# A change to a kernel

A Trainium2 kernel in Tile. Each change is traced through the code before it is run; then its result is given, and at the end why.

## The inputs

From the reference program:

~~~python
D_MODEL = 1024
BATCH = 1
SEQ = 1024
DEPTH = 2
HEAD_DIM = 64
N_HEADS = D_MODEL // HEAD_DIM
D_FF = 4 * D_MODEL
DECAY_LORA = 64
AAA_LORA = 64
GATE_LORA = 160
N_SHIFT_MIX = 6
BLOCK_Q = 128
N_A_LAYERS = DEPTH // 2
N_B_LAYERS = DEPTH - N_A_LAYERS
NORM_EPS = 1e-6
GN_EPS = 64e-5
kernel_name = "rwkv7_fox_yoco_hybrid"
_drawn_inputs = setup_inputs
def setup_inputs(seed: int = 0) -> dict:
    key = jax.random.key(seed)
    ks = iter(jax.random.split(key, 40))
    D, H, N, F = D_MODEL, N_HEADS, HEAD_DIM, D_FF
    nA, nB = N_A_LAYERS, N_B_LAYERS
    nrm = lambda shape, s: s * jax.random.normal(next(ks), shape, jnp.float32)
    gain = lambda shape: 1.0 + nrm(shape, 0.05)
    decay_base = jnp.linspace(-6.5, -1.5, D, dtype=jnp.float32)
    inp = {}
    inp["x"] = jax.random.normal(next(ks), (BATCH, SEQ, D), jnp.float32)
    inp["rwkv_norm_g"] = gain((nA, D))
    inp["rwkv_mu"] = jax.random.uniform(next(ks), (nA, N_SHIFT_MIX, D), jnp.float32)
    inp["rwkv_w_rkv"] = nrm((nA, 3, D, D), D ** -0.5)
    inp["rwkv_w0"] = decay_base[None] + nrm((nA, D), 0.1)
    inp["rwkv_w1"] = nrm((nA, D, DECAY_LORA), D ** -0.5)
    inp["rwkv_w2"] = nrm((nA, DECAY_LORA, D), 0.1 * DECAY_LORA ** -0.5)
    inp["rwkv_a0"] = nrm((nA, D), 0.1)
    inp["rwkv_a1"] = nrm((nA, D, AAA_LORA), D ** -0.5)
    inp["rwkv_a2"] = nrm((nA, AAA_LORA, D), 0.1 * AAA_LORA ** -0.5)
    inp["rwkv_g1"] = nrm((nA, D, GATE_LORA), D ** -0.5)
    inp["rwkv_g2"] = nrm((nA, GATE_LORA, D), GATE_LORA ** -0.5)
    inp["rwkv_k_k"] = 0.85 + nrm((nA, D), 0.05)
    inp["rwkv_k_a"] = 1.0 + nrm((nA, D), 0.05)
    inp["rwkv_r_k"] = nrm((nA, H, N), 0.1)
    inp["rwkv_lnx_w"] = gain((nA, D))
    inp["rwkv_lnx_b"] = nrm((nA, D), 0.02)
    inp["rwkv_w_o"] = nrm((nA, D, D), 0.5 * D ** -0.5)
    inp["kv_norm_g"] = gain((D,))
    inp["kv_w"] = nrm((D, 2 * D + H), D ** -0.5)
    inp["kv_f_bias"] = jax.random.uniform(next(ks), (H,), jnp.float32, 0.5, 3.0)
    inp["k_norm_g"] = gain((H, N))
    inp["attn_norm_g"] = gain((nB, D))
    inp["attn_w_q"] = nrm((nB, D, D), D ** -0.5)
    inp["q_norm_g"] = gain((nB, H, N))
    inp["attn_w_o"] = nrm((nB, D, D), 0.5 * D ** -0.5)
    inp["mlp_norm_g"] = gain((DEPTH, D))
    inp["mlp_w_in"] = nrm((DEPTH, D, F), D ** -0.5)
    inp["mlp_w_out"] = nrm((DEPTH, F, D), 0.5 * F ** -0.5)
    return inp
def setup_inputs(seed=0):
    import zlib
    import numpy as np
    out = dict(_drawn_inputs(seed))
    spreads = {}
    factors = {'rwkv_w1': 8.0,
     'rwkv_w2': 8.0,
     'rwkv_a0': 4.564,
     'rwkv_a1': 4.69,
     'rwkv_a2': 4.699,
     'rwkv_k_k': 4.335,
     'rwkv_k_a': 3.537,
     'rwkv_lnx_w': 4.108,
     'rwkv_lnx_b': 8.0,
     'kv_norm_g': 4.897,
     'k_norm_g': 8.0,
     'attn_norm_g': 8.0,
     'q_norm_g': 8.0}
    for name, (base, spread) in spreads.items():
        noise = np.random.default_rng([zlib.crc32(name.encode()), seed]).standard_normal(out[name].shape)
        drawn = base * np.exp(spread * noise) if base else spread * noise
        out[name] = __import__('jax').numpy.asarray(drawn.astype(out[name].dtype))
    for name, factor in factors.items():
        out[name] = (out[name] * factor).astype(out[name].dtype)
    return out
~~~

## The kernel

This version passes the check below. Parts that the changes do not touch are left out, as marked.

~~~python
import math
from contextlib import ExitStack, nullcontext
import concourse.bass as bass
import concourse.tile as tile
from concourse import mybir
from concourse.masks import make_identity
F32 = mybir.dt.float32
F32R = mybir.dt.float32r
AF = mybir.ActivationFunctionType
ALU = mybir.AluOpType
AX = mybir.AxisListType
PSUM = bass.MemoryType.PSUM
DRAM = bass.MemoryType.DRAM
P = 128
T = 1024
D = 1024
H = 16
N = 64
NK = D // P
C = 64
NCH = T // C
HC = NCH // 2
# ... lines 23 to 32 left out
HALF = [slice(0, 64), slice(64, 128)]
ENG = {
    "m0": {"n0": "spss", "n1": "vvvvvvvv", "r": "vsvssvssssssssss", "Bh": "ssssssss", "Bl": "ppppvpvv", "t1":
        "vvvv", "t2": "vvvv", "t3": "vvvv", "t4": "vpvp", "T1h": "psps", "T1l": "vpvp", "T2h": "ssss", "T2l": "vvvv",
        "T3h": "svsv", "T3l": "vpvp", "T4h": "ssss", "T4l": "ppvv", "B22h": "ssvs", "B22l": "vpvp", "wh":
        "sssvsssssvssss", "wl": "pppppvppvpppvv", "wf": "vvvvvvvp"},
    "m1": {"n0": "vvvv", "n1": "vvvvvvvv", "r": "vssvssssssssssss", "Bh": "pvspssss", "Bl": "vpvvvppv", "t1":
        "vpvv", "t2": "vvvv", "t3": "pvpv", "t4": "pvvv", "T1h": "ssss", "T1l": "pppp", "T2h": "ssss", "T2l": "vvvv",
        "T3h": "vvss", "T3l": "vvvv", "T4h": "ssss", "T4l": "vpvv", "B22h": "sssp", "B22l": "pvpp", "wh":
        "ssssssssvvvvvp", "wl": "pppvpvvpvvvvpv", "wf": "ppppvvvv"},
    "q": {"n0": "vvvv", "n1": "vvsvvvvv", "r": "ssssssssssssssss", "Bh": "vvvvvvvv", "Bl": "vpvpvpvp", "t1": "ppvv",
        "t2": "vvvv", "t3": "vpvv", "t4": "vvvv", "T1h": "ssss", "T1l": "pppp", "T2h": "ssss", "T2l": "vpvv", "T3h":
        "spvv", "T3l": "vpvp", "T4h": "ssss", "T4l": "vpvp", "B22h": "vsss", "B22l": "vvpp", "wh": "spspsssssssvss",
        "wl": "vpvpvpvvvvpvpv", "wf": "pvvvvpvv", "wg": "ssssssssssssssss"},
}
class K:
    pass
def engine(k, e):
    return {"v": k.nc.vector, "s": k.nc.scalar, "p": k.nc.gpsimd}[e]
def copy_on(k, e, out, x):
    (k.nc.scalar.copy if e == "s" else engine(k, e).tensor_copy)(out, x)
def scale_on(k, e, out, x, col):
    if e == "s":
# ... lines 56 to 72 stand in the diff
    k.ident = cp.tile([P, P], F32, name="ident")
    make_identity(nc, k.ident)
# ... lines 75 to 81 stand in the diff
    vec = lambda ap: ap.rearrange("(c p) -> c p", p=P)
    heads = lambda ap: ap.rearrange("h (e f) -> (h e f)", f=1)
    groups = [[("rwkv_norm_g", vec(a["rwkv_norm_g"][0])),
               ([f"mu{j}" for j in range(6)], a["rwkv_mu"][0].rearrange("j (c p) -> (j c) p", p=P))],
              [("a0", vec(a["rwkv_a0"][0])), ("k_k", vec(a["rwkv_k_k"][0])),
               ("k_a", vec(a["rwkv_k_a"][0])), ("r_k", vec(heads(a["rwkv_r_k"][0]))),
               ("kv_norm_g", vec(a["kv_norm_g"])), ("attn_norm_g", vec(a["attn_norm_g"][0])),
               ("k_norm_g", vec(heads(a["k_norm_g"]))), ("q_norm_g", vec(heads(a["q_norm_g"][0]))),
               ("mlp_norm_g0", vec(a["mlp_norm_g"][0])), ("mlp_norm_g1", vec(a["mlp_norm_g"][1]))]]
    for g, group in list(enumerate(groups))[which:which + 1]:
        rows = pool.tile([P, P], F32, tag="rows", name="rows")
        names = []
        for name, ap in group:
            new = name if isinstance(name, list) else [name]
# ... lines 96 to 114 stand in the diff
    nc.gpsimd.dma_start(k.f_bias, a["kv_f_bias"].rearrange("(h o) -> h o", o=1))
    def derive(name, src, mul, add):
        t = k.const.tile([P, NK], F32, name="c_" + name)
        nc.vector.tensor_scalar(t, k.col[src], mul, add, op0=ALU.mult, op1=ALU.add)
        k.col[name] = t
    derive("k_a1", "k_a", -0.5, 1.0)
    derive("k_ah", "k_a", 0.5, 0.0)
    derive("k_kh", "k_k", 0.5, 0.0)
    derive("a0h", "a0", 0.5, 0.0)
    derive("q_norm_g8", "q_norm_g", 0.125, 0.0)
def rwkv_keep(k):
    cp, dr = k.const, k.dram
# ... lines 127 to 129 left out
    k.d_vb = dr.tile([T, D], F32, name="d_vb")
# ... lines 131 to 136 left out
def prep_pools(k, prep, a, lp):
# ... lines 138 to 156 left out
def head_sums(k, xs):
    sums = k.psB.tile([P, HC, 2], F32, tag="psB", name="sums")
    for c in range(HC):
        k.nc.tensor.matmul(sums[:, c], flat(xs[c // 4][:, 2 * (c % 4):2 * (c % 4) + 2]), k.heads, start=True, stop=True)
    return sums
def beside(copy, dst, sums):
    for h, hs in enumerate(HALF):
        for c in range(2):
            copy(dst[hs, c::2], sums[HALF[c], :, h])
def prep_unit(k, p, hf, pool, kt, lora):
    nc, w = k.nc, k.pw
    cc = slice(HC * hf, HC * hf + HC)
    col = {n: a[:, p:p + 1] for n, a in k.col.items()}
# ... lines 170 to 172 left out
    a = lora_a(k, lora, p, hf)
    kt = kt[:, 512 * hf:512 * hf + 512].rearrange("p (c t) -> p c t", t=C)
    L = k.psA.tile(H3, F32, tag="psA", name="L")
# ... lines 176 to 179 left out
    nc.scalar.activation(E[:, :, 1:C + 1], L, AF.Exp, scale=-0.5 * EXPH)
    Em = tl("Em")
    nc.scalar.activation(Em, L, AF.Exp, scale=0.5 * EXPH)
# ... lines 183 to 187 left out
    nc.scalar.activation(sq, kt, AF.Square, scale=col["k_k"])
    nc.vector.scalar_tensor_tensor(KK, kt, col["k_k"], E[:, :, 0:C], op0=ALU.mult, op1=ALU.mult)
    nc.sync.dma_start(k.d_KR[cc, :, p, 0].rearrange("c q t -> q c t"), KK)
    nc.vector.tensor_tensor(Em, kt, Em, op=ALU.mult)
    nc.vector.tensor_scalar(BK[:, :, 0, :], a, 1.0, col["k_kh"], op0=ALU.add, op1=ALU.mult)
    nc.vector.tensor_tensor(BK[:, :, 0, :], Em, BK[:, :, 0, :], op=ALU.mult)
    nc.scalar.activation(a, a, AF.Identity, scale=col["k_ah"], bias=col["k_a1"])
    nc.vector.tensor_tensor(BK[:, :, 1, :], Em, a, op=ALU.mult)
# ... lines 196 to 199 left out
def prep_pair(k, p, units):
# ... lines 201 to 204 left out
    np_ = [k.psA.tile([P, HC, C], F32, tag="psA", name="np_") for _ in HALF]
    for c in range(NCH):
        for h, hs in enumerate(HALF):
            _, KK, BK = units[c // HC]
# ... lines 209 to 220 left out
def prep_receptance(k, p, hf, pool):
# ... lines 222 to 228 left out
    kt = pool.tile([P, HC, C], F32, tag=v, name="kr", bufs=n)
# ... lines 230 to 241 left out
def prep_inverse(k, b):
# ... lines 243 to 245 left out
    ones = Tb.rearrange("p g t m -> p g (t m)")
    nc.gpsimd.memset(ones, 0.0)
    nc.gpsimd.memset(ones[:, :, 0:1024:33], 1.0)
    for j in range(31):
        n, m = 31 - j, j + 1
        S = [P, 2, n, m]
# ... lines 252 to 259 left out
def rec_pools(k, ctx, a):
    nc, tc = k.nc, k.tc
    k.rc = ctx.enter_context(tc.tile_pool(name="rc", bufs=1, reuse_waits="tile"))
    k.rw = ctx.enter_context(tc.tile_pool(name="rw", bufs=2, reuse_waits="tile"))
    k.rw1 = ctx.enter_context(tc.tile_pool(name="rw1", bufs=1, reuse_waits="tile"))
    k.rzz = ctx.enter_context(tc.tile_pool(name="rzz", bufs=2, reuse_waits="tile"))
# ... lines 266 to 268 left out
    k.psA = ctx.enter_context(tc.tile_pool(name="rpA", bufs=3, space=PSUM, reuse_waits="tile"))
# ... lines 270 to 279 left out
    for half in range(2):
# ... lines 281 to 292 left out
    def matmul(self, *args, **kw):
        return self.tc.keep_in_program_order(self.tc.nc.tensor.matmul(*args, **kw))
    def transpose(self, *args):
        return self.tc.keep_in_program_order(self.tc.nc.tensor.transpose(*args))
# ... lines 297 to 334 left out
    aps = [k.psA.tile([P, 4, 2, C], F32, tag="psA", name="ap") for _ in HALF]
# ... lines 336 to 340 left out
def rec_turn(k, s, p4):
    tp = k.psA.tile([P, 4, P], F32, tag="psA", name="tp")
# ... lines 343 to 349 left out
    op = k.psA.tile([P, NK // 2, 32], F32, tag="psA", name="op")
# ... lines 351 to 360 left out
    op2 = k.psA.tile([P, NK // 2, 32], F32, tag="psA", name="op2")
# ... lines 362 to 429 left out
    nc.vector.tensor_tensor(Y, Y, rs.unsqueeze(2).broadcast_to(S3), op=ALU.mult)
# ... lines 431 to 438 left out
    zp = k.psA.tile([P, NK, C], F32, tag="psA", name="zp")
# ... lines 440 to 445 left out
def stage_recurrence(k, a, tile_of, gates):
    nc, tc = k.nc, k.tc
    with ExitStack() as ctx:
# ... lines 449 to 471 left out
        ss = k.rc.tile([P, NK], F32, name="ssx")
        def squares():
            while late:
                tt, zl = late.pop(0)
                tc.keep_in_program_order(nc.scalar.activation(zl.rearrange("p a b -> p (a b)"), xt[tt], AF.Square,
                                                              accum_out=ss[:, tt:tt + 1]))
# ... lines 478 to 500 left out
        def gate(s):
            c = s["c"]
            if c % 2 == 0:
                zs.append([k.rzz.tile([P, NK, P], F32R, tag=t, name=t) for t in ("zh", "zl")])
# ... lines 505 to 586 left out
        raw = first_half(k, xt, k.col["mlp_norm_g0"], "spss", "vsvssvss", k.rz, lambda i: [hn[i]],
                         lambda: k.psA.tile([P, 512], F32, tag="psA", name="tp"))
        def last_row(junk, pool):
            ss = pool.tile([P, 1], F32, name="ss")
# ... lines 591 to 598 left out
def split(k, pool, src, shape, hi_eng, lo_eng, tag="", dst=None):
# ... lines 600 to 609 left out
    lo_eng.tensor_tensor(lo, src, hi.bitcast(F32), op=ALU.subtract)
    return hi, lo
def load_w(k, ap, shape, q=None, hi_eng=None, lo_eng=None, gain=None):
    nc = k.nc
    raw = k.wp.tile([P, 1024], F32, tag="raw", name="raw", bufs=k.rawb)
    n = 1
    for d in shape[1:]:
        n *= d
    part = shape[0]
    def view(t):
        v = t[:part, :n]
        return v.rearrange("p (a b) -> p a b", b=shape[2]) if len(shape) == 3 else v
    (q or nc.sync).dma_start(view(raw), ap)
    hi = k.wp.tile([P, 1024], F32R, tag="whi", name="whi")
    lo = k.wp.tile([P, 1024], F32R, tag="wlo", name="wlo")
    if gain is not None:
        for j in range(shape[1]):
            nc.scalar.mul(view(hi)[:, j], view(raw)[:, j], gain[:, j:j + 1])
            nc.vector.scalar_tensor_tensor(view(lo)[:, j], view(raw)[:, j], gain[:, j:j + 1],
                                           view(hi)[:, j].bitcast(F32), op0=ALU.mult, op1=ALU.subtract)
# ... lines 630 to 638 left out
def row_squares(k, x, junk, ss):
    with k.tc.high_priority(offset=PRIO):
        k.nc.scalar.activation(junk, x, AF.Square, accum_out=ss)
def rows_rstd(k, pool, ss, rstd):
    with k.tc.high_priority(offset=PRIO):
        k.nc.vector.tensor_tensor(ss[:, 0], ss[:, 0], ss[:, 1], op=ALU.add)
        rsqrt_small(k, pool, rstd, ss[:, 0], 1.0 / D, 1e-6, tag="r")
def norm_T(k, ps_tile, xt, emit, tile_of, eng, half):
    hts = []
    for i in range(4 * half, 4 * half + 4):
        h = tile_of(i)
        with nullcontext() if half else k.tc.high_priority(offset=PRIO):
            for j, t in enumerate(h):
                n = D // len(h)
                scale_on(k, eng[i % 4], t, xt[i][:, j * n:j * n + n], k.rstd[i])
        hts.append(h)
    for kt in range(NK):
        tp = ps_tile()
        for j, h in enumerate(hts):
            h, c = h[kt * len(h) // NK], kt % (NK // len(h)) * P
            k.pe.transpose(tp[:, j * P:j * P + P], h[:, c:c + P], k.ident)
        emit(kt, half, tp)
def cols_of(pair, s):
    return pair[0][..., s], pair[1][..., s]
def proj_pairs(k, ps, xs, w, emit, lo_eng):
    nc = k.nc
    wv = w.rearrange("(k p) e -> p k e", p=P)
    G = w.shape[1] // 256
# ... lines 667 to 669 left out
    for g in range(G):
        pcs, nxt = nxt, pieces(g + 1) if g + 1 < G else None
        o = [[ps.tile([P, 512], F32, tag="mm", name="mm") for _ in range(2)] for _ in range(2)]
        for i, e in [(i, e) for i in range(NK) for e in range(2)] if g in (0, G - 1) else \
                [(i, e) for e in range(2) for i in range(NK)]:
            hi, lo = pcs[i // 4]
            es = slice(e * P, e * P + P)
            for wt, part in ((hi, 0), (hi, 1), (lo, 0)):
                for half in range(2):
                    nc.tensor.matmul(o[e][half], wt[:, i % 4, es], xs[i][part][:, 512 * half:512 * half + 512],
                                     start=i == 0 and wt is hi and part == 0, stop=i == NK - 1 and wt is lo)
            if i == NK - 1:
                emit(2 * g + e, o[e])
def proj_tokens(k, bank, xs, w, emit, lo_eng):
    wv = w.rearrange("(k p) e -> p k e", p=P)
    G, B = w.shape[1] // 256, T // 256
    for g in range(G):
        pcs = [load_w(k, wv[:, 4 * q:4 * q + 4, 256 * g:256 * g + 256], [P, 4, 256], lo_eng=lo_eng) for q in range(2)]
        os_ = [bank().rearrange("p (j e) -> p j e", j=2) for _ in range(B)]
        for i, b in [(i, b) for i in range(NK) for b in range(B)] if g in (0, G - 1) else \
                [(i, b) for b in range(B) for i in range(NK)]:
            o, (xh, xl), (wh, wl) = os_[b], xs[i], (t[:, i % 4] for t in pcs[i // 4])
            for j in range(2):
                ts = slice((2 * b + j) * P, (2 * b + j + 1) * P)
                for n, (x, y) in enumerate(((xh, wh), (xh, wl), (xl, wh))):
                    k.nc.tensor.matmul(o[:, j], x[:, ts], y, start=j == 0 and i == 0 and n == 0,
# ... lines 696 to 731 stand in the diff
    with ExitStack() as ctx, ExitStack() as prep:
        hp = ctx.enter_context(tc.tile_pool(name="a_h", bufs=1, reuse_waits="tile"))
        hT = [hp.tile([P, T + 1], F32, name=f"hT{i}") for i in range(NK)]
        k.wp = ctx.enter_context(tc.tile_pool(name="a_w", bufs=3, reuse_waits="tile"))
        k.rawb = 2
        mp = ctx.enter_context(tc.tile_pool(name="a_mix", bufs=8, reuse_waits="tile"))
        tp_ = ctx.enter_context(tc.tile_pool(name="a_t", bufs=2, reuse_waits="tile"))
        ps = ctx.enter_context(tc.tile_pool(name="a_ps", bufs=4, space=PSUM, reuse_waits="tile"))
# ... lines 740 to 747 stand in the diff
            with tc.high_priority(offset=PRIO):
                for i in range(NK):
                    t = tp_.tile([P, T], F32, tag="t", name="t")
                    nc.scalar.mul(t, hT[i][:, 1:T + 1], mu1[:, i:i + 1])
                    nc.vector.scalar_tensor_tensor(t, hT[i][:, 0:T], mu[:, i:i + 1], t, op0=ALU.mult, op1=ALU.add)
# ... lines 753 to 759 stand in the diff
        def tick():
            if live:
                with tc.high_priority(offset=PRIO):
                    prep_pair(k, *live.pop(0))
        def emit_k(e, o):
            kt = tp_.tile([P, T], F32, tag="o", name="kt", bufs=3)
            for hf in range(2):
                nc.scalar.copy(kt[:, 512 * hf:512 * hf + 512], o[hf])
            if e % 2 == 0:
                lora_w(k, lora, e // 2)
            units = []
            for hf in range(2):
                units.append(prep_unit(k, e, hf, tp_, kt, lora))
                tick()
            live.append((e, units))
        proj_pairs(k, ps, xk, wr[1], emit_k, nc.vector)
# ... lines 776 to 781 left out
        with tc.high_priority(offset=GP):
            loads = [prep_receptance(k, 0, hf, tp_) for hf in range(2)]
        def emit_r(e, o):
            with tc.high_priority(offset=PRIO):
                kr = []
                for hf in range(2):
                    kr.append(receptance(k, e, hf, o[hf], *loads.pop(0)))
                    if e + 1 < NK:
                        loads.append(prep_receptance(k, e + 1, hf, tp_))
                nc.scalar.copy(k.bon[:, :, 2 * e:2 * e + 2], head_sums(k, kr))
            if e == 1:
                prep_inverse(k, 0)
        proj_pairs(k, ps, xr, wr[0], emit_r, nc.vector)
        prep_inverse(k, 1)
        xv = mix(3)
        lnb = k.pi.tile([P, D], F32, name="lnb")
        nc.sync.dma_start(lnb, a["rwkv_lnx_b"].broadcast_to([P, D]))
        def emit_v(g, b, o):
            tv = tp_.tile([P, 2, 256], F32, tag="v", name="tv", bufs=3)
            nc.scalar.copy(tv, o)
# ... lines 802 to 806 left out
            else:
                nc.vector.tensor_tensor(vb, tv.rearrange("p j (h v) -> p j h v", v=N),
                                        k.bon[:, 2 * b:2 * b + 2, 4 * g:4 * g + 4].unsqueeze(3).broadcast_to([P, 2, 4, N]),
                                        op=ALU.mult)
            vb = vb.rearrange("p j h v -> p j (h v)")
            nc.vector.tensor_tensor(vb, vb, lnb[:, 256 * g:256 * g + 256].unsqueeze(1).broadcast_to([P, 2, 256]), op=ALU.add)
            nc.sync.dma_start(k.d_vb[256 * b:256 * b + 256, 256 * g:256 * g + 256].rearrange("(j t) e -> t j e", t=P), vb)
            nc.scalar.dma_start(k.d_v[256 * b:256 * b + 256, 256 * g:256 * g + 256].rearrange("(j t) e -> t j e", t=P), tv)
        turn = iter(range(P))
        def bank():
            pool, tag = (k.psA, "psA") if next(turn) % 7 < 3 else (ps, "mm")
            return pool.tile([P, 512], F32, tag=tag, name="mm")
        proj_tokens(k, bank, xv, wr[2], emit_v, nc.vector)
        prep.close()
        tile_of = right()
        with tc.high_priority(offset=GP):
            weights = gate_weights(k, a, tile_of)
        xg = mix(5)
        k.wo_early = ExitStack()
        k.woe = k.wo_early.enter_context(tc.tile_pool(name="r_we", bufs=1, side="right", reuse_waits="tile"))
# ... lines 827 to 864 stand in the diff
        nc.sync.dma_start(raw[64 * q:64 * q + 64], a["rwkv_w2"][0])
    bias = tp_.tile([P, D], F32, tag="o", name="l_rb", bufs=3)
    nc.gpsimd.memset(bias[64:128], 0.0)
    for q in (64, 96):
        nc.sync.dma_start(bias[q:q + 1], a["rwkv_w0"])
    nc.vector.tensor_copy(wh, raw)
    nc.vector.tensor_tensor(wl[0:64], raw[0:64], wh[0:64].bitcast(F32), op=ALU.subtract)
    nc.vector.tensor_copy(wl[64:128], bias[64:128])
    nc.vector.tensor_tensor(wl[96:97], bias[96:97], wl[64:65].bitcast(F32), op=ALU.subtract)
    raw = tp_.tile([P, D], F32, tag="o", name="l_ra", bufs=3)
    for q in range(2):
        nc.sync.dma_start(raw[64 * q:64 * q + 64], a["rwkv_a2"][0])
    ah, al = (lp.tile([P, D], F32R, name=f"la{n}") for n in "hl")
    split(k, None, raw, None, nc.vector, nc.vector, dst=(ah, al))
    return (ZW, ZB, wh, wl), (ZA, ah, al)
def lora_w(k, lora, g):
    nc = k.nc
    ZW, ZB, wh, wl = lora[0]
    fs = slice(256 * g, 256 * g + 256)
    k.th = []
    for b in range(4):
        o = k.psA.tile([P, 2, 256], F32, tag="psA", name="lw_ps")
        for j in range(2):
            ts = slice(P * (2 * b + j), P * (2 * b + j) + P)
            nc.tensor.matmul(o[:, j], ZW[:, ts], wh[:, fs], start=j == 0, stop=False)
            nc.tensor.matmul(o[:, j], ZB[:, ts], wl[:, fs], start=False, stop=j == 1)
        t = k.pw.tile([P, 2, 256], F32, tag=f"th{b}", name=f"th{b}")
        nc.scalar.activation(t, o, AF.Tanh, scale=0.5)
        nc.scalar.add(t, t, 1.0)
        k.th.append(t)
def lora_a(k, lora, p, hf):
    nc = k.nc
    ZA, ah, al = lora[1]
    fs, s = slice(p * P, p * P + P), slice(512 * hf, 512 * hf + 512)
    o = k.psA.tile([P, 512], F32, tag="psA", name="la_ps")
    nc.tensor.matmul(o, ah[:, fs], ZA[:, s], start=True, stop=False)
    nc.tensor.matmul(o, al[:, fs], ZA[:, s], start=False, stop=True)
    t = k.pw.tile([P, HC, C], F32, tag="a", name="a", bufs=2)
    nc.scalar.activation(flat(t), o, AF.Tanh, scale=0.5, bias=k.col["a0h"][:, p:p + 1])
    return t
def wo_raw(k, a, pool, i, bufs, pin):
    wv = a["rwkv_w_o"][0].rearrange("(j q h v) e -> j h q v e", q=2, h=2, v=C)
    raw = pool.tile([P, D], F32, tag="woraw", name="woraw", bufs=bufs)
    for q, hs in enumerate(HALF):
        pin(k.nc.sync.dma_start(raw[hs], wv[i // 2, i % 2, q]))
    return raw
def gate_weights(k, a, tile_of):
# ... lines 912 to 916 left out
    raws = [k.wp.tile([P, 1024], F32, tag="raw", name="raw", bufs=2) for _ in range(2)]
# ... lines 918 to 920 left out
    for h in range(2):
        turn = lambda t: t.rearrange("p (j q h v) -> p h j q v", q=2, h=2, v=C)[:, h]
        put = lambda t: t.rearrange("p (j h q v) -> p h j q v", q=2, h=2, v=C)[:, h]
        split(k, None, turn(raws[0]), None, nc.scalar, nc.gpsimd, dst=(put(gh), put(gl)))
        nc.scalar.copy(put(g3)[0:96], turn(raws[1])[0:96])
        nc.gpsimd.tensor_tensor(put(g3)[64:96], turn(raws[1])[64:96], put(g3)[64:96].bitcast(F32), op=ALU.subtract)
    return ws, gh, gl, g3
def gate(k, weights, xg, bank, tp_, tile_of):
    nc, pin = k.nc, k.tc.keep_in_program_order
# ... lines 930 to 932 left out
    for half in range(2):
        s = slice(512 * half, 512 * half + 512)
        os_ = [bank() for _ in range(2)]
        for i in range(NK):
            xh, xl = cols_of(xg[i], s)
            for (wh, wl), o, m in zip(ws, os_, (128, 32)):
                for q, (w, x) in enumerate(((wh, xh), (wl, xh), (wh, xl))):
                    k.pe.matmul(o[0:m], w[:, i], x, start=i == 0 and q == 0, stop=i == NK - 1 and q == 2)
        for e, m in ((0, 128), (1, 32)):
            o = os_[e]
            t = tp_.tile([P, 512], F32, tag="v", name="sg", bufs=3)
            pin(nc.scalar.activation(t[0:m], o[0:m], AF.Tanh, scale=0.5))
            nc.vector.tensor_scalar(t[0:m], t[0:m], 0.5, 0.5, op0=ALU.mult, op1=ALU.add)
            nc.scalar.copy(hi[e][0:m, s], t[0:m])
            if e == 0:
                nc.vector.tensor_tensor(lo[:, s], t, hi[0][:, s].bitcast(F32), op=ALU.subtract)
# ... lines 949 to 953 left out
        for half in range(2):
# ... lines 955 to 971 left out
def operand_pools(k, ctx, names):
    return {n: ctx.enter_context(k.tc.tile_pool(name="x" + n, bufs=1, reuse_waits="tile")) for n in names.split()}
class Operands:
    def __init__(self, k, pools, gcol, raw, n0, r):
        self.k, self.pools, self.gcol, self.raw, self.n0, self.r, self.X = k, pools, gcol, raw, n0, r, {}
    def tile(self, name, part, dt=F32):
        return self.pools[name].tile([P, NK // 2, 512], dt, tag=part, name=f"x{part}{name}")
    def __getitem__(self, name):
        return [(self.X[name][0][:, i], self.X[name][1][:, i]) for i in range(NK // 2)]
    def split(self, name, src, step, place=None, pin=lambda x: x, each=None):
# ... lines 982 to 998 left out
        raw = self.raw
# ... lines 1000 to 1010 left out
        raw = self.raw
# ... lines 1012 to 1016 left out
        raw = self.raw
# ... lines 1018 to 1022 left out
    raw = {b: pool.tile([P, NK // 2, 512], F32, tag=f"KRz{i}", name="raw") for i, b in enumerate(("B11", "B21"))}
# ... lines 1024 to 1033 left out
def mlp_in(k, a, l, xt, row, z, raw):
    nc, tc, ps = k.nc, k.tc, k.ps
    with ExitStack() as ctx:
        def pool(name):
            return ctx.enter_context(tc.tile_pool(name=name, bufs=2, reuse_waits="tile"))
# ... lines 1039 to 1059 left out
        def part(src):
            S = [mp["parts"].tile([P, NK // 2, P], F32R, tag=t, name=t, bufs=5) for t in ("ah", "al")]
# ... lines 1062 to 1064 left out
        def square(x, o=None):
            nc.scalar.activation(x, x if o is None else o, AF.Relu)
            nc.scalar.activation(x, x, AF.Square)
# ... lines 1068 to 1081 left out
        def products(pr):
            A = load(pr)
            def form(dst, x, y, op):
                nc.vector.tensor_tensor(A[dst], A[x], A[y], op=op)
            for an, bn in ((n, dict(SEVEN)[n]) for n in IN_ORDER):
                src = an
                if an == "S2":
# ... lines 1089 to 1092 left out
                    src = "S"
                elif an == "S3":
                    form("A21", "A11", "A21", ALU.subtract)
                    src = "A21"
                elif an == "S4":
                    form("S", "A12", "S", ALU.subtract)
                    src = "S"
                ah, al = S1 if an == "S1" else part(A[src])
                o = ps.tile([P, 512], F32, tag="mm", name="mm")
# ... lines 1102 to 1128 left out
            o = [ps.tile([P, 512], F32, tag="mm", name="mm") for _ in range(2)]
# ... lines 1130 to 1140 left out
        with tc.high_priority(offset=PRIO):
            A = load(0, lambda h: row(2 + h))
# ... lines 1143 to 1151 left out
        X.second(xt, lambda: ps.tile([P, 512], F32, tag="mm", name="tp"))
        S1 = {n: part(A1[n]) for n in names}
        H.append([row(2 + f) for f in range(2)])
        A = load(0)
# ... lines 1156 to 1171 left out
    with k.tc.high_priority(offset=PRIO):
        pin(k.nc.scalar.activation(junk, d, AF.Square, accum_out=SS[g][:, h, t:t + 1]))
# ... lines 1174 to 1189 left out
def mlp_out(k, a, l, xt, row, out, norm, first, mid=None, early=None):
    nc, tc, ps = k.nc, k.tc, k.ps
    KP = F // 512
    with ExitStack() as ctx:
# ... lines 1194 to 1218 left out
        for names in (("A11", "A12"), ("S2", "S1"), ("S3", "S4"), ("A22",)):
            banks = {an: [ps.tile([P, 512], F32, tag="mm", name="mm") for _ in range(4)] for an in names}
            for q in range(KP):
# ... lines 1222 to 1233 left out
                elif names[0] == "S2":
                    b11, b12, b22 = (right(n, q) for n in ("B11", "B12", "B22"))
                    t1 = minus(b12, b12, b11)
# ... lines 1237 to 1243 left out
                if mid is not None and names == ("A22",) and q == KP // 2:
                    tps = [ps.tile([P, 512], F32, tag="mm", name="tp") for _ in range(4)]
# ... lines 1246 to 1293 left out
def forget_gates(k, a, ps, pool, sp, X):
    nc = k.nc
    raw = pool.tile([P, NK, H], F32, tag="wf", name="wf", bufs=1)
    nc.sync.dma_start(raw, a["kv_w"][:, 2 * D:2 * D + H].rearrange("(k p) e -> p k e", p=P))
    nc.vector.tensor_tensor(raw, raw, k.col["kv_norm_g"].unsqueeze(2).broadcast_to([P, NK, H]), op=ALU.mult)
    S = pool.tile([P, NK, 48], F32R, tag="wfs", name="wfs", bufs=1)
    nc.gpsimd.memset(S.bitcast(F32), 0.0)
    split(k, None, raw, None, nc.vector, nc.vector, dst=(S[:, :, 0:H], S[:, :, 32:32 + H]))
# ... lines 1302 to 1305 left out
    for half in range(2):
        s = slice(512 * half, 512 * half + 512)
        o = ps.tile([P, 512], F32, tag="mm", name="mm")
# ... lines 1309 to 1324 left out
    nc.scalar.activation(e_, e_, AF.Ln, bias=1.0)
# ... lines 1326 to 1331 left out
def proj_seven(k, ps, p0, p1, p2, pool, w_tile, tick, X, w, gain, emit, number):
    nc = k.nc
    A = {}
# ... lines 1335 to 1345 left out
    for q, (an, bn) in enumerate([("A11", "B11"), ("A12", "B21"), ("S1", "T1"), ("S2", "T2"), ("S3", "T3"),
# ... lines 1347 to 1356 left out
        src = A[an if an[0] == "A" else "A21" if an == "S3" else "S"]
# ... lines 1358 to 1360 left out
        o = [ps.tile([P, 512], F32, tag="mm", name="mm") for _ in range(2)]
# ... lines 1362 to 1385 left out
def qkv_first(k, a, pool):
    ws = []
    for h in range(2):
        ws.append(pool.tile([P, NK // 2, 512], F32, tag="w", name="w", bufs=2))
# ... lines 1390 to 1399 left out
def stage_qkv(k, a, xt, xs, raw, p0, W, late):
    nc, tc, ps = k.nc, k.tc, k.ps
    with ExitStack() as ctx:
# ... lines 1403 to 1415 left out
        def heads_T(dst, gcol, f0):
            def norm(Cs):
                with tc.high_priority(offset=PRIO):
                    n = len(Cs)
                    o3 = [C[:, b].rearrange("p (h n) -> p h n", n=N) for C in Cs for b in range(2)]
                    ss = sp.tile([P, 2 * n, 8], F32, tag=f"hss{n}", name="hss")
# ... lines 1422 to 1429 left out
            def emit(fh, th, Cb, wait=4, normed=False):
                if not normed:
                    norm([Cb])
                def turn():
                    for j in range(2):
                        tp = ps.tile([P, 512], F32, tag="mm", name="tp")
                        for q in range(4):
                            c0 = 256 * (q % 2) + j * P
                            k.pe.transpose(tp[:, q * P:q * P + P], Cb[:, q // 2, c0:c0 + P], k.ident)
                        f = f0 + 256 * fh + j * P
                        t = pool.tile([P, 512], F32, tag="ht", name="ht")
                        nc.scalar.mul(t, tp, gcol[:, f // P:f // P + 1])
                        nc.sync.dma_start(dst[f:f + P, 512 * th:512 * th + 512], t)
                later.append([wait, turn])
# ... lines 1444 to 1454 left out
        mm = lambda name: ps.tile([P, 512], F32, tag="mm", name=name)
# ... lines 1456 to 1462 left out
        pin = tc.keep_in_program_order
# ... lines 1464 to 1472 left out
        with tc.high_priority(offset=PRIO):
# ... lines 1474 to 1499 left out
        sp = ctx.enter_context(tc.tile_pool(name="q_s", bufs=3, reuse_waits="tile"))
# ... lines 1501 to 1515 left out
def stage_attention(k, a, op):
    nc, tc = k.nc, k.tc
    A, B = [], []
    wo = op.tile([P, D], F32, name="aw")
    with ExitStack() as ctx:
        lp, pp, vp, dp, bp, kp, kk = (ctx.enter_context(tc.tile_pool(name="t_" + n, bufs=b, reuse_waits="tile"))
                                      for n, b in (("l", 4), ("p", 2), ("v", 2), ("d", 4), ("b", 3), ("k", 2), ("kk", 2)))
        sp = ctx.enter_context(tc.tile_pool(name="t_s", bufs=6, reuse_waits="tile"))
        ps_s = ctx.enter_context(tc.tile_pool(name="t_ps", bufs=2, space=PSUM, reuse_waits="tile"))
        ps_t = ctx.enter_context(tc.tile_pool(name="t_pt", bufs=3, space=PSUM, reuse_waits="tile"))
# ... lines 1526 to 1528 left out
        raws = [kp.tile([P, T], F32, tag="raw", name="raw", bufs=4) for _ in range(4)]
        def scores(u):
            Q, K1, K2, SM, bias, diag = u.pair
# ... lines 1532 to 1556 left out
        def transposes(u, part):
# ... lines 1558 to 1563 left out
            if bn > 0:
                for j in range(2):
                    tp = ps_t.tile([P, 4, P], F32, tag="tp", name="tp")
# ... lines 1567 to 1584 left out
        def normalise(p, o_sb, SM, q):
            nc.vector.reciprocal(SM, SM)
            if p < NK - 1:
                tp = ps_t.tile([P, 4, P], F32, tag="tp", name="smT")[:, 0]
# ... lines 1589 to 1599 left out
            else:
                W = bp.tile([P, NK, 2, 64], F32, tag="b", name="W")
                nc.vector.tensor_copy(W, SM.rearrange("p j b -> p b j").unsqueeze(3).broadcast_to([P, NK, 2, 64]))
                A.append([op.tile([P, T], F32R, name=f"{x}a{p}") for x in ("hi", "lo")])
                for h in range(2):
                    hs = slice(512 * h, 512 * h + 512)
                    R = ps_t.tile([P, 4, P], F32, tag="tp", name="R")
# ... lines 1607 to 1610 left out
        def load(p, pin=lambda x: x):
# ... lines 1612 to 1614 left out
            Q = [kp.tile([P, T], F32R, tag=f"Q{j}", name=f"Q{j}") for j in range(2)]
            bias, diag = [], []
            SM = sp.tile([P, 2, NK], F32, tag="SM", name="SM", bufs=2)
# ... lines 1618 to 1625 left out
                t = raws.pop() if raws else kp.tile([P, T], F32, tag="raw", name="raw", bufs=4)
# ... lines 1627 to 1657 left out
        with tc.high_priority(offset=PRIO):
# ... lines 1659 to 1684 left out
def stage_attn_out(k, a, xt, A, B, mid):
    nc, tc, ps = k.nc, k.tc, k.ps
    with ExitStack() as ctx:
        up = ctx.enter_context(tc.tile_pool(name="w_u", bufs=1, reuse_waits="tile"))
        junk = up.tile([P, D], F32, name="junk")
        ss = up.tile([P, NK], F32, name="ss")
# ... lines 1691 to 1693 left out
            raw = rp.tile([P, D], F32, tag="raw", name="awraw", bufs=2)
# ... lines 1695 to 1717 left out
        banks = lambda: [ps.tile([P, 512], F32, tag="mm", name="mm") for _ in range(2)]
# ... lines 1719 to 1731 left out
def trunk(ctx, tc, a, out):
# ... lines 1733 to 1735 left out
    k.const = ctx.enter_context(tc.tile_pool(name="const", bufs=1, reuse_waits="tile"))
# ... lines 1737 to 1745 left out
    k.rstd = [k.rstd4[i // 4][:, i % 4:i % 4 + 1] for i in range(NK)]
# ... lines 1747 to 1749 left out
    def psum(stack):
        k.ps = stack.enter_context(tc.tile_pool(name="ps", bufs=8, space=PSUM, reuse_waits="tile"))
    def blocks(i):
        return k.rz.tile([P, 2, T], F32, tag=f"KRz{i}", name="z")
    with ExitStack() as xs, ExitStack() as c2:
        def right():
            xp = xs.enter_context(tc.tile_pool(name="xr", bufs=1, side="right", reuse_waits="tile"))
# ... lines 1757 to 1760 left out
        xt, raw = stage_recurrence(k, a, k.right, steps)
# ... lines 1762 to 1765 left out
        raw, q0 = {}, []
        def early(an, q):
            if (an, q) == ("S3", 4):
                q0.append(qkv_first(k, a, qw))
            elif (an, q) == ("A22", 2):
                q0.append(q0[0]())
# ... lines 1772 to 1774 left out
    with ExitStack() as c2:
        with tc.tile_pool(name="oT", bufs=1, side="right", reuse_waits="tile") as op:
# ... lines 1777 to 1783 left out
            stage_attn_out(k, a, xt, *o, lambda hn: raw.update(first_half(
                k, xt, k.col["mlp_norm_g1"], "vvvv", "vssvssss", k.rz, hn,
                lambda: k.ps.tile([P, 512], F32, tag="mm", name="tp"))))
# ... lines 1787 to 1809 left out
~~~

## The check

Each version is built for the chip and then run in the instruction-level simulator with its race detector on. The run must end, and the outputs must be finite and agree with the reference within bounds. A version can fail by a data race, a semaphore race, a deadlock, NaN or inf, wrong values, a read of memory that it has not written, or a refusal by the build. The simulator fills memory that was never written with NaN and refuses most reads of bytes that still belong to an earlier tile. Tile gives a tile its slot at its first write; tiles of one tag take their slots in the order in which the code first writes them, while other ready work may be reordered; a deadlock over slots is found when the kernel is built.

## Change 1, to the kernel above

~~~diff
--- before.py
+++ after.py
@@ -56,17 +56,17 @@
         k.nc.scalar.mul(out, x, col)
     else:
         engine(k, e).tensor_scalar(out, x, col, None, op0=ALU.mult)
-def rsqrt_small(k, pool, out, x, scale, eps, tag=""):
+def rsqrt_small(k, pool, out, x, scale, eps, tag="", pin=lambda x: x):
     nc = k.nc
     shape = list(x.shape)
     v = pool.tile(shape, F32, tag="rs_v" + tag, name="rs_v")
     t = pool.tile(shape, F32, tag="rs_t" + tag, name="rs_t")
-    nc.scalar.activation(t, x, AF.Ln, scale=scale, bias=k.eps[eps][0:shape[0]])
-    nc.vector.tensor_scalar(v, x, -0.5 * scale, -0.5 * eps, op0=ALU.mult, op1=ALU.add)
-    nc.scalar.activation(out, t, AF.Exp, scale=-0.5)
-    nc.vector.tensor_tensor(v, v, out, op=ALU.mult)
-    nc.vector.tensor_tensor(v, v, out, op=ALU.mult)
-    nc.vector.scalar_tensor_tensor(out, v, 1.5, out, op0=ALU.add, op1=ALU.mult)
+    pin(nc.scalar.activation(t, x, AF.Ln, scale=scale, bias=k.eps[eps][0:shape[0]]))
+    pin(nc.vector.tensor_scalar(v, x, -0.5 * scale, -0.5 * eps, op0=ALU.mult, op1=ALU.add))
+    pin(nc.scalar.activation(out, t, AF.Exp, scale=-0.5))
+    pin(nc.vector.tensor_tensor(v, v, out, op=ALU.mult))
+    pin(nc.vector.tensor_tensor(v, v, out, op=ALU.mult))
+    pin(nc.vector.scalar_tensor_tensor(out, v, 1.5, out, op0=ALU.add, op1=ALU.mult))
 def make_consts(k):
     nc = k.nc
     cp = k.const
@@ -75,7 +75,7 @@
     k.eps = {e: cp.tile([P, 1], F32, name=f"eps{i}") for i, e in enumerate((1e-6, 64e-5))}
     for e, t in k.eps.items():
         nc.vector.memset(t, e)
-def load_cols(k, a, pool, ps, which):
+def load_cols(k, a, pool, which):
     nc = k.nc
     if which == 0:
         k.col = {}
@@ -96,19 +96,20 @@
             nc.gpsimd.dma_start(rows[8 * len(names):8 * (len(names) + len(new))], ap)
             names += new
         n = 8 * len(names)
-        tp = ps.tile([P, P], F32, tag="mm", name="pc_ps")
-        nc.tensor.transpose(tp[:, :n], rows[:n, :], k.ident[:n, :n])
+        tp = k.psB.tile([P, P], F32, tag="psB", name="pc_ps")
+        k.pe.transpose(tp[:, :n], rows[:n, :], k.ident[:n, :n])
         cols = k.const.tile([P, n], F32, name=f"cols{g}")
-        nc.vector.tensor_copy(cols, tp[:, :n])
+        k.tc.keep_in_program_order(nc.vector.tensor_copy(cols, tp[:, :n]))
         for i, name in enumerate(names):
             k.col[name] = cols[:, 8 * i:8 * i + 8]
         if g == 0:
+            mug, nmug = (k.const.tile([P, 6, NK], F32, name=x) for x in ("c_mug", "c_nmug"))
+            gn = cols[:, 0:8].unsqueeze(1).broadcast_to([P, 6, NK])
+            k.tc.keep_in_program_order(nc.vector.tensor_tensor(
+                mug, cols[:, 8:56].rearrange("p (j c) -> p j c", c=NK), gn, op=ALU.mult))
+            k.tc.keep_in_program_order(nc.vector.tensor_tensor(nmug, gn, mug, op=ALU.subtract))
             for j in range(6):
-                t1 = k.const.tile([P, NK], F32, name=f"c_mug{j}")
-                nc.vector.tensor_tensor(t1, k.col[f"mu{j}"], k.col["rwkv_norm_g"], op=ALU.mult)
-                t2 = k.const.tile([P, NK], F32, name=f"c_nmug{j}")
-                nc.vector.tensor_tensor(t2, k.col["rwkv_norm_g"], t1, op=ALU.subtract)
-                k.col[f"mug{j}"], k.col[f"nmug{j}"] = t1, t2
+                k.col[f"mug{j}"], k.col[f"nmug{j}"] = mug[:, j], nmug[:, j]
     if which == 0:
         return
     k.f_bias = k.const.tile([H, 1], F32, name="f_bias")
@@ -696,36 +697,69 @@
                                        stop=j == 1 and i == NK - 1 and n == 2)
             if i == NK - 1:
                 emit(g, b, o)
-def mix_input(k, a, hT, ps, early):
-    nc, tc = k.nc, k.tc
+def mix_input(k, a, hT, ps, tp_):
+    nc, tc, pin = k.nc, k.tc, k.tc.keep_in_program_order
     with tc.tile_pool(name="a_x", bufs=8, reuse_waits="tile") as xp, \
             tc.tile_pool(name="a_s", bufs=3, reuse_waits="tile") as sp:
-        hts = []
+        xs, ss, hts = [], [], {}
         for i in range(NK):
             nc.vector.memset(hT[i][:, 0:1], 0.0)
+        for i in range(NK):
             x = xp.tile([P, D], F32, tag="x", name="x")
-            nc.sync.dma_start(x, a["x"][0, i * P:i * P + P, :])
-            ss = sp.tile([P, 1], F32, tag="ss", name="ss")
+            pin(nc.sync.dma_start(x, a["x"][0, i * P:i * P + P, :]))
+            xs.append(x)
+            if i == 3:
+                raw = lora_raw(k, a, tp_)
+        def square(i):
+            ss.append(sp.tile([P, 1], F32, tag="ss", name="ss"))
             junk = sp.tile([P, D], F32, tag="junk", name="junk")
-            nc.scalar.activation(junk, x, AF.Square, accum_out=ss)
+            pin(nc.scalar.activation(junk, xs[i], AF.Square, accum_out=ss[i]))
+        def scale(i):
             rstd = sp.tile([P, 1], F32, tag="rstd", name="rstd")
-            rsqrt_small(k, sp, rstd, ss, 1.0 / D, 1e-6)
-            nc.vector.tensor_scalar(x, x, rstd, None, op0=ALU.mult)
-            hts.append(x)
-            if i == 3:
-                load_cols(k, a, sp, ps, 0)
-                early()
-            if i % 4 == 3:
-                t0 = 1 + 128 * (i - 3)
-                for kt in range(NK):
-                    tp = ps.tile([P, 512], F32, tag="mm", name="tp")
-                    for j in range(4):
-                        nc.tensor.transpose(tp[:, j * P:j * P + P], hts[i - 3 + j][:, kt * P:kt * P + P], k.ident)
-                    if kt % 2:
-                        nc.vector.tensor_copy(hT[kt][:, t0:t0 + 512], tp)
-                    else:
-                        nc.scalar.copy(hT[kt][:, t0:t0 + 512], tp)
-        load_cols(k, a, sp, ps, 1)
+            rsqrt_small(k, sp, rstd, ss[i], 1.0 / D, 1e-6, pin=pin)
+            pin(nc.vector.tensor_scalar(xs[i], xs[i], rstd, None, op0=ALU.mult))
+        def turn(i, tps):
+            for kt in range(NK):
+                j = i % 4 * P
+                k.pe.transpose(tps[kt][:, j:j + P], xs[i][:, kt * P:kt * P + P], k.ident)
+        def banks(order):
+            pools = {"m": (ps, "mm"), "a": (k.psA, "psA"), "b": (k.psB, "psB")}
+            return [pools[x][0].tile([P, 512], F32, tag=pools[x][1], name="tp") for x in order]
+        def put(half, tps):
+            t0 = 1 + 512 * half
+            for kt, tp in enumerate(tps):
+                if kt % 2:
+                    pin(nc.vector.tensor_copy(hT[kt][:, t0:t0 + 512], tp))
+                else:
+                    pin(nc.scalar.copy(hT[kt][:, t0:t0 + 512], tp))
+        for i in range(4):
+            square(i)
+            if i == 1:
+                load_cols(k, a, sp, 0)
+            if i == 0:
+                scale(0)
+                tps = banks("mmmmaaa")
+            else:
+                if i == 1:
+                    tps += banks("b")
+                    turn(0, tps)
+                scale(i)
+                turn(i, tps)
+        square(4)
+        W = [lora_weights(k, raw, tp_, "nmug")]
+        put(0, tps)
+        o = lora_sums(k, ps, W[0], hT, 0, 1)
+        scale(4)
+        W.append(lora_weights(k, raw, tp_, "mug"))
+        for i in range(5, NK):
+            square(i)
+            scale(i)
+        tps = banks("aaabmmma")
+        for i in range(4, NK):
+            turn(i, tps)
+        put(1, tps)
+        load_cols(k, a, sp, 1)
+    return W, o
 def stage_mix(k, a, right):
     nc, tc = k.nc, k.tc
     rwkv_keep(k)
@@ -740,8 +774,7 @@
         k.psA = ctx.enter_context(tc.tile_pool(name="psA", bufs=3, space=PSUM, reuse_waits="tile"))
         k.psB = ctx.enter_context(tc.tile_pool(name="psB", bufs=1, space=PSUM, reuse_waits="tile"))
         wr = a["rwkv_w_rkv"][0]
-        lw = []
-        mix_input(k, a, hT, ps, lambda: lw.extend(lora_weights(k, a, tp_)))
+        W, z1p = mix_input(k, a, hT, ps, tp_)
         def mix(j):
             res = []
             mu, mu1 = k.col[f"mug{j}"], k.col[f"nmug{j}"]
@@ -753,7 +786,7 @@
                     res.append(split(k, mp, t, [P, T], nc.scalar, nc.vector))
             return res
         lp = prep.enter_context(tc.tile_pool(name="a_l", bufs=1, reuse_waits="tile"))
-        lora = lora_in(k, a, hT, ps, lp, lw, tp_)
+        lora = lora_in(k, a, hT, ps, lp, W, z1p, tp_)
         xk = mix(2)
         prep_pools(k, prep, a, lp)
         live = []
@@ -827,38 +860,44 @@
         k.woraw = [wo_raw(k, a, k.woe, i, 2, tc.keep_in_program_order) for i in EARLY[:2]]
         with tc.high_priority(offset=GP):
             return gate(k, weights, xg, bank, tp_, tile_of)
-def lora_weights(k, a, tp_):
+def lora_raw(k, a, tp_):
+    raw = tp_.tile([P, NK, P], F32, tag="t", name="l_raw")
+    for i, src in enumerate((a["rwkv_w1"][0], a["rwkv_a1"][0])):
+        k.tc.keep_in_program_order(k.nc.sync.dma_start(raw[:, :, 64 * i:64 * i + 64],
+                                                       src.rearrange("(k p) e -> p k e", p=P)))
+    return raw
+def lora_weights(k, raw, tp_, of):
+    W = tp_.tile([P, NK, P], F32, tag="o", name="l_w", bufs=3)
+    for i, j in enumerate((1, 4)):
+        s = slice(64 * i, 64 * i + 64)
+        k.tc.keep_in_program_order(k.nc.vector.tensor_tensor(
+            W[:, :, s], raw[:, :, s], k.col[f"{of}{j}"].unsqueeze(2).broadcast_to([P, NK, 64]), op=ALU.mult))
+    return W
+def lora_sums(k, ps, w, hT, half, sh, o=None):
+    o = ps.tile([P, 512], F32, tag="mm", name="z1p") if o is None else o
+    for i in range(NK):
+        k.pe.matmul(o, w[:, i], hT[i][:, sh + 512 * half:sh + 512 * half + 512], start=i == 0 and sh == 1,
+                    stop=i == NK - 1 and sh == 0)
+    return o
+def lora_in(k, a, hT, ps, lp, W, o, tp_):
     nc = k.nc
-    raw = tp_.tile([P, NK, P], F32, tag="t", name="l_raw")
-    W = [tp_.tile([P, NK, P], F32, tag="o", name=f"l_w{i}", bufs=3) for i in range(2)]
-    for i, (src, j) in enumerate(((a["rwkv_w1"][0], 1), (a["rwkv_a1"][0], 4))):
-        s = slice(64 * i, 64 * i + 64)
-        nc.sync.dma_start(raw[:, :, s], src.rearrange("(k p) e -> p k e", p=P))
-        for w, n in zip(W, (f"nmug{j}", f"mug{j}")):
-            nc.gpsimd.tensor_tensor(w[:, :, s], raw[:, :, s], k.col[n].unsqueeze(2).broadcast_to([P, NK, 64]),
-                                    op=ALU.mult)
-    return W
-def lora_in(k, a, hT, ps, lp, W, tp_):
-    nc = k.nc
-    z1 = tp_.tile([P, T], F32, tag="t", name="z1")
     ZW, ZB, ZA = (lp.tile([P, T], F32R, name=n) for n in ("ZW", "ZB", "ZA"))
-    ones = tp_.tile([P, T], F32, tag="t", name="l_one")
+    ones = tp_.tile([P, 512], F32, tag="v", name="l_one", bufs=3)
     nc.gpsimd.memset(ones[64:128], 1.0)
-    nc.scalar.copy(ZB[64:128], ones[64:128])
     for half in range(2):
         s = slice(512 * half, 512 * half + 512)
-        o = ps.tile([P, 512], F32, tag="mm", name="z1p")
-        for i in range(NK):
-            for w, sh in ((W[0], 1), (W[1], 0)):
-                nc.tensor.matmul(o, w[:, i], hT[i][:, sh + 512 * half:sh + 512 * half + 512],
-                                 start=i == 0 and sh == 1, stop=i == NK - 1 and sh == 0)
-        nc.scalar.activation(z1[0:64, s], o[0:64], AF.Tanh)
-        nc.vector.tensor_copy(z1[64:128, s], o[64:128])
-        nc.scalar.copy(ZW[0:64, s], z1[0:64, s])
-        nc.scalar.copy(ZA[64:128, s], z1[64:128, s])
+        nc.scalar.copy(ZB[64:128, s], ones[64:128])
+        z1 = tp_.tile([P, 512], F32, tag="v", name="z1", bufs=3)
+        if half:
+            o = lora_sums(k, ps, W[0], hT, half, 1)
+        lora_sums(k, ps, W[1], hT, half, 0, o)
+        nc.scalar.activation(z1[0:64], o[0:64], AF.Tanh)
+        nc.vector.tensor_copy(z1[64:128], o[64:128])
+        nc.scalar.copy(ZW[0:64, s], z1[0:64])
+        nc.scalar.copy(ZA[64:128, s], z1[64:128])
         nc.gpsimd.tensor_copy(ZB[0:64, s], ZW[0:64, s].bitcast(F32))
-        nc.vector.tensor_tensor(ZW[64:128, s], z1[0:64, s], ZW[0:64, s].bitcast(F32), op=ALU.subtract)
-        nc.vector.tensor_tensor(ZA[0:64, s], z1[64:128, s], ZA[64:128, s].bitcast(F32), op=ALU.subtract)
+        nc.vector.tensor_tensor(ZW[64:128, s], z1[0:64], ZW[0:64, s].bitcast(F32), op=ALU.subtract)
+        nc.vector.tensor_tensor(ZA[0:64, s], z1[64:128], ZA[64:128, s].bitcast(F32), op=ALU.subtract)
     raw = tp_.tile([P, D], F32, tag="o", name="l_rw", bufs=3)
     wh, wl = (lp.tile([P, D], F32R, name=f"lw{n}") for n in "hl")
     for q in range(2):
~~~

### Trace

1. Hunks in order.
- `rsqrt_small`: optional `pin` round six instructions; arithmetic unchanged.
- `load_cols`: `pc_ps` moves from pool `ps`, tag "mm", to `k.psB` (bufs=1); transpose via `k.pe`; copy pinned; `mug`, `nmug` become two [P,6,NK] tiles.
- `mix_input`: eight x loads first; `square`, `scale`, `turn`, `put`; eight PSUM tiles live at once over "mm" (4), "psA" (3), "psB" (1); LoRA sums started early; returns `W, o`.
- `stage_mix`: the two call sites.
- `lora_raw`, `lora_weights`, `lora_sums`, `lora_in`: weights on VectorE; `ones` and `z1` become [P,512] tiles of tag "v", bufs=3; accumulation order changed.

2. `mug`. Group 0 holds 1 + 6 names, so n = 56. `cols[:, 0:8]` is the norm gain; `cols[:, 8:56]` is 48 columns, j = 6, c = 8. The source rows are "(j c)", so column 8+8j+c is mu_j chunk c. `mug = mu*g`, `nmug = g - mug`, equal to the removed loop. Both inputs are SBUF, partition 0. `mug[:, j]` is [P,8], which fits `mu[:, i:i + 1]` and `unsqueeze(2)`.

3. First loop, by hand.
- i=0: `square(0)`, `scale(0)`, seven tiles declared, none written.
- i=1: `square(1)`; `load_cols(0)` writes `pc_ps` into the one psB slot, and the pinned VectorE copy frees it. Tile b is declared. `turn(0)` first-writes tps[0..3] (mm 0-3), tps[4..6] (psA 0-2), tps[7] (psB).
- Can tps[7] wait for ever on psB? The copy out of `pc_ps` needs the `rows` DMAs on GpSimd, the earlier PE transpose, and `scale(0)` ahead of it on VectorE. None needs `turn(0)`. The slot frees.
- i=2, 3: `turn` writes columns 256:384 and 384:512 (j = `i % 4 * P`). After i=3 all 512 columns of all eight tiles are written.
Each tile is 512 fp32, one bank; eight live tiles fill eight banks: 4+3+1.

4. Four transposes into one bank at different times. The Trainium skill, PSUM — Partial Sum Buffer, states that a first-flagged write clears bits and not data, and that four transposes packed in a bank are sound because nothing accumulates. No reader touches a bank before `put`. Earlier columns survive.

5. Tag "ss", bufs=3. ss[3] needs ss[0] released: its readers are the Ln and the `tensor_scalar` of `scale(0)`, earlier in program order. ss[4] is written before `put(0)` and needs ss[1], read in `scale(1)`. ss[7] needs ss[4], read in `scale(4)`, which precedes `square(5)`. "junk", "rstd", "rs_v", "rs_t" are each finished inside their call. `ss[i]` indexes correctly since `square` runs for i = 0..7 in order.

6. Tag "x", bufs=8: eight tiles, eight slots, so no pinned load waits. `lora_raw` takes one of two "t" slots after x3; its two DMAs cover columns 0:64 and 64:128. It is released after the "mug" `lora_weights`, before `mix(2)` needs both slots. `k.col["nmug1"]` exists, since `load_cols(0)` ran at i=1.

7. `z1p` and the second set of banks. `lora_sums(..., 0, 1)` needs an mm slot; `put(0)` frees tps[0..3]. It reads `hT[i][:, 1:513]`, all written by `put(0)` with t0 = 1. The tile o stays live until `lora_in`, holding one mm slot.
`banks("aaabmmma")`: a×4, b×1, m×3. The mm count: o plus three is four, which fits. The psB count: one, freed by `put(0)`. The psA count: indices 0, 1, 2 and 7, four tiles against `bufs=3`.

8. Does the fourth psA tile get a slot in time? `turn(4, tps)` writes, for kt = 0..7, columns 0:128 of each tile. kt = 0, 1, 2 take the three psA slots. kt = 7 first-writes tps[7] and needs a psA slot. One frees only when tps[0], [1] or [2] is released, after its copy in `put(1)`. That copy reads `tp` whole, 512 columns, so it depends on `turn(5)`, `turn(6)`, `turn(7)` for that kt.
Those transposes stand after (i=4, kt=7) in program order. All are issued through `k.pe.transpose`. The printed method is `return self.tc.keep_in_program_order(self.tc.nc.tensor.transpose(*args))`. The assignment of `k.pe` is left out; the printed class with `matmul` and `transpose` is the one matching these calls.

9. The cycle, with numbers. T(4,7) waits for a psA slot. The slot waits for the ScalarE copy `hT[0][:, 513:1025]`. The copy waits for T(5,0), T(6,0), T(7,0). T(5,0) is pinned behind T(4,7). The same holds for tps[1] and tps[2]. Does anything open the cycle? Without the pin, the scheduler could run T(5..7, 0), then the copy, then T(4,7): tag order alone asks only that tps[7] be first written after tps[2]. With every transpose pinned, that reordering is barred. The name states the intent; the exact edge that `keep_in_program_order` draws is not printed, and the Trainium skill does not say.

10. A counter-check of step 9. Is a pin weaker than step 9 takes it, for instance binding only to the instruction before it? The instruction before T(5,0) in the program is T(4,7) itself, so the edge exists on that reading as well. Is the eighth bank reachable otherwise? Live at T(4,7): o, three mm, three psA, one psB, which is eight tiles, all banks. A ninth live tile has no bank. The author's string places the overflow tile last, as though `put(1)` frees tps[0] first; that needs kt-major order, but the loop is `for i in range(4, NK): turn(i, tps)`, i-major. The cycle stands.

11. The rest, briefly. `load_cols(1)` takes psB after the copy of tps[3]; no later dependence. `lora_in`, half 0: `lora_sums(W[1], 0, 0, o)` reads columns 0:512 including the memset column 0; start was set at i=0, sh=1, stop at i=7, sh=0; o owns its bank, so other banks' transposes leave its bits alone. Half 1 reads 513:1025 and 512:1024, written by the two `put` calls. Tag "v": `ones`, z1, z1 are three tiles in three slots, 2 KiB each, as `tv`. Tag "o": W0, W1, `l_rw` fill three; `bias` waits for one of them, such as W0, freed by half-1 sums that need no `bias`. The subtractions into `ZW` and `ZA` write partitions 64:128 from inputs that both start at 0, and the reverse, so each of these instructions' two inputs share a quadrant. `ones[64:128]` is the only part written and the only part read.

12. Weighing. Values, shapes and first writes close in steps 2-7 and 11. One fault remains: four psA tiles on three slots, with the first write of the fourth pinned ahead of the transposes that complete the other three. It is a slot cycle, independent of timing, and is met when the kernel is built, before any run. The doubt lies in how strictly the pin binds. The forecast is a deadlock.

Verdict before the run: it deadlocks (chance of passing: 24 in 100).

### Result

The version deadlocked.

~~~text
DeadlockException: Deadlock detected!
Tile l_rb_487 (needed by I-488, InstMemset from kernel.py::906) is waiting for a slot of tag 'o' of pool 'a_t' (bufs=3); all of that tag's slots are held by l_rw_482, l_w_282, l_w_312.
Tile tp_361 (needed by I-369, InstMatmult from kernel.py::297) is waiting for a slot of tag 'psA' of pool 'psA' (bufs=3); all of that tag's slots are held by tp_354, tp_355, tp_356.
Tile whi_595 (needed by I-597, InstTensorCopy from kernel.py::608) is waiting for a slot of tag 'whi' (without tag= or offset=, a tile's tag is its name) of pool 'a_w' (bufs=3); all of that tag's slots are held by whi_577, whi_583, whi_589.
Tile raw_919 (needed by I-920, InstDMACopy from kernel.py::623) is waiting for a slot of tag 'raw' (without tag= or offset=, a tile's tag is its name) of pool 'a_w' (bufs=2); all of that tag's slots are held by raw_593, raw_913.
If the tiles on a line above must be live at the same time, raise bufs= for their tag or give some of them another tag.
  line 1844, in kernel: with tile.TileContext(nc, **TCKW) as tc:
~~~

## Trying a fix

Steps 8 and 9 found it: tp_361 is tps[7], the fourth "a" of banks("aaabmmma"), and tp_354, tp_355, tp_356 are tps[0] to tps[2] on psA's three slots. I-369, at kernel.py::297, is the pinned transpose. The waits for o, whi and raw follow behind it.

~~~diff
--- before.py
+++ after.py
@@ -719,6 +719,6 @@
             rsqrt_small(k, sp, rstd, ss[i], 1.0 / D, 1e-6, pin=pin)
             pin(nc.vector.tensor_scalar(xs[i], xs[i], rstd, None, op0=ALU.mult))
-        def turn(i, tps):
-            for kt in range(NK):
+        def turn(i, tps, kts=range(NK)):
+            for kt in kts:
                 j = i % 4 * P
                 k.pe.transpose(tps[kt][:, j:j + P], xs[i][:, kt * P:kt * P + P], k.ident)
@@ -726,7 +726,8 @@
             pools = {"m": (ps, "mm"), "a": (k.psA, "psA"), "b": (k.psB, "psB")}
             return [pools[x][0].tile([P, 512], F32, tag=pools[x][1], name="tp") for x in order]
-        def put(half, tps):
+        def put(half, tps, kts=range(NK)):
             t0 = 1 + 512 * half
-            for kt, tp in enumerate(tps):
+            for kt in kts:
+                tp = tps[kt]
                 if kt % 2:
                     pin(nc.vector.tensor_copy(hT[kt][:, t0:t0 + 512], tp))
@@ -756,7 +757,8 @@
             scale(i)
         tps = banks("aaabmmma")
-        for i in range(4, NK):
-            turn(i, tps)
-        put(1, tps)
+        for kts in (range(NK - 1), range(NK - 1, NK)):
+            for i in range(4, NK):
+                turn(i, tps, kts)
+            put(1, tps, kts)
         load_cols(k, a, sp, 1)
     return W, o
~~~

Seven tiles beside the LoRA sum fill eight banks: four mm, three psA, one psB. Their transposes and copies now all precede the first write of tps[7], so its psA slot comes from the copy of tps[0], which needs nothing later. The x tiles simply live longer, in eight slots of their own. Tag "o" then drains through the pinned half-1 sums. A hidden fault further on, such as a race or a later slot cycle, is the remaining risk; no count in the printed lines points to one. Chance of passing: 88 in 100.

The patched version passed the check.

The run confirms that splitting off kt = 7 removes the deadlock and that the other three waits went with it; the patched version was not run on a chip. The patch cures the fault. It keeps every pin and all eight banks, and gives up only the place of the kt = 7 transposes of xs[4] to xs[6]: they now come after the kt = 0 to 6 transposes of xs[7], and the first of them waits for a psA slot that the copies of `put` free. The first half, with 4+3+1 tiles, needs no mending.

## Why change 1 failed

The rule is the message's own: tiles of one tag that are live together cannot outnumber `bufs`. A tile beyond that count must be first written after a release that needs nothing behind it in pinned order.

Before the change the loop was kt-major. Each `tp` got its four transposes and was copied out at once, so no tile had to stay live while another was begun, and these transposes were not pinned.

On a chip. The build stops while the instructions are being ordered, so no program exists and nothing reaches a chip.

The trace in hindsight. Steps 7 to 9 decided it, and the result bears them out. Step 7's "which fits" for mm holds too: o plus three is four. Step 8 rested on the left-out assignment of `k.pe`, and steps 9 and 10 on the unprinted edge of `keep_in_program_order`. The message's line 297 is the `return` line of the printed `transpose` method (line 296, moved by one by the change), so the waiting instruction is a pinned one. The deadlock settles that these transposes were not reordered round the wait. The unpinned escape order of step 9 was not run. Step 10's remark on the author's intent was a guess, and its claim that freeing tps[0] first "needs kt-major order" was too strong: the patched version does not go kt-major throughout, and splits off only the last tile. The trace named no second fault, and the pass of the patched version showed none.

To carry over. When a change fills several tiles piecewise in pinned order and releases them only at the end, count the live tiles per tag against `bufs`, including accumulators held open across the loop. A tile beyond `bufs` has to be first written after a release that depends neither on that write nor on anything ordered behind it.
